# Hybrid layer: indexed sparse attention, pooling, memory attention, mixture of experts

A Trainium2 kernel in raw Bass, and a series of changes to it. Each change is traced through the code, then its result is given.

The front part projects 256 rows through split weight blocks, runs three branches, merges them and routes each row to 4 of 32 experts. The expert loop then runs `rounds` times over groups of 8 experts, each handling up to 64 gathered rows. In it the tensor engine does the gathers, the up and down matmuls and the transposes. The vector engine builds `sel_slot`, `put`, `hot` and the activation products, and the scalar engine copies transposed PSUM banks back to SBUF. Hand-overs between these three engines are semaphore counts that grow by a fixed amount per expert, and bank 5 serves both as `PUT_BANK` and as `DOWN_BANK`.

## The inputs

The reference program's inputs, by name, type and shape:

~~~text
x: float32 [1, 256, 1024]
mem: float32 [1, 256, 1024]
norm_mix_g: float32 [1, 1024]
w_in: float32 [1, 1024, 2632]
w_gate: float32 [1, 1024, 3072]
b_gate: float32 [1, 3072]
w_proj_attn: float32 [1, 512, 1024]
w_proj_pool: float32 [1, 256, 1024]
w_proj_mem: float32 [1, 256, 1024]
pool_w_group: float32 [1, 4, 64, 64]
pool_scale: float32 [1, 256]
mem_norm_g: float32 [1, 1024]
w_mem_kv: float32 [1, 1024, 512]
w_out: float32 [1, 1024, 1024]
norm_ffn_g: float32 [1, 1024]
w_router: float32 [1, 1024, 32]
b_router: float32 [1, 32]
w_up: float32 [1, 32, 1024, 2048]
b_up: float32 [1, 32, 2048]
w_down: float32 [1, 32, 1024, 1024]
b_down: float32 [1, 32, 1024]
norm_final_g: float32 [1024]
~~~

## The kernel

This version passes the check below. Parts that the changes do not touch are left out, as marked.

~~~python
from contextlib import ExitStack
import concourse.bass as bass
from concourse import mybir
F32 = mybir.dt.float32
BF16 = mybir.dt.bfloat16
F32R = mybir.dt.float32r
I32 = mybir.dt.int32
ALU = mybir.AluOpType
ACT = mybir.ActivationFunctionType
AX = mybir.AxisListType
P = 128
S = 256
B = S // P
D = 1024
KC = D // P
M = 256
HEADS = 8
IHEADS = 8
MHEADS = 4
MPAIRS = MHEADS // 2
PAIRS = (MHEADS + HEADS) // 2
HD = 64
ROPE = 16
HALF = ROPE // 2
TOPK = S // 4
G = 4
NE = 32
TOP = 4
FE = 1024
EPS = 1e-6
ALPHA = 1.702
LIMIT = 7.0
SLOTS = 64
MAX_ROUNDS = S // SLOTS
BIG = 3.0e38
TAKEN = -3.4e38
UNSEL = -1.0e30
C_Q, C_K, C_V, C_IQ, C_IK, C_IW, C_U, C_QM = 0, 512, 1024, 1536, 2048, 2112, 2120, 2376
IN_W = 2632
A_W = C_QM - C_IK
GB = 2 * KC + 2
N_CONST = 9
RING_SLOTS = 4
RS = 4096
FRONT = ["A", "IQ", "Q", "K", "V", "QM", "KV", "G0", "G1", "G2", "G3", "G4", "G5", "PA", "PPM", "O0", "O1"]
UP_W = 2 * FE
UP_CHUNKS = D // P
DOWN_W = 2 * D
DOWN_SLOTS = FE // P // 2
DOWN0 = UP_CHUNKS * UP_W
RING_W = DOWN0 + DOWN_SLOTS * DOWN_W
PIECE_W = 2 * UP_W
UP_PIECES = UP_CHUNKS // 2
DOWN_PIECES = DOWN_SLOTS // 2
PIECES = UP_PIECES + DOWN_PIECES
WSLOTS = 11
GROUP = 8
ROUND_SKIPS = ((), (2,), (1, 10), (3, 9), (3, 8))
SLOT_OF = [s for skips in ROUND_SKIPS for s in range(WSLOTS) if s not in skips]
USES = [SLOT_OF.count(s) for s in range(WSLOTS)]
USE_OF = [SLOT_OF[:m].count(s) for m, s in enumerate(SLOT_OF)]
PIECE_BEFORE = [max(n for n in range(-GROUP * PIECES, m) if SLOT_OF[n] == s) for m, s in enumerate(SLOT_OF)]
assert UP_W == DOWN_W and len(SLOT_OF) == GROUP * PIECES and NE % GROUP == 0 and SLOT_OF[:WSLOTS] == list(range(WSLOTS))
UNITS = [(name, "rows", j) for name in ("A", "IQ", "Q", "K", "V") for j in range(KC // 2)]
UNITS += [("QM", "cols", c) for c in range(2)]
# ... lines 66 to 68 left out
P_UNIT = UNITS.index(("P", "cols", 0))
O_UNIT = UNITS.index(("O0", "rows", 0))
assert FRONT.index("PPM") == FRONT.index("PA") + 1 and FRONT.index("PA") % RING_SLOTS < RING_SLOTS - 1
XE_BANK, PUT_BANK, ACT_BANK, DOWN_BANK, XET_BANK = 2, 5, 0, 5, 1
SUM_BANKS = (3, 4, 6, 7)
UNIT_SLOTS = 3
UNIT_W = 1024
# ... lines 76 to 106 left out
JOBS = psum_jobs()
FILLED = {name: n + 1 for n, (name, _) in enumerate(JOBS)}
BANK = {name: n % 8 for n, (name, _) in enumerate(JOBS)}
OWNER = dict(JOBS)
EMPTIED = {}
# ... lines 112 to 117 left out
LAST_USE = {"KV": FILLED["vm"]}
LAST_SPLIT = {name: n + 1 for n, (name, _, _) in enumerate(UNITS)}
# ... lines 120 to 133 left out
def hybrid_layer_kernel(nc, x, mem, w_in, w_gate, w_proj_attn, w_proj_pool, w_proj_mem, gains, pool_w_group,
# ... lines 135 to 137 left out
    with ctx:
        def sb(name, shape, dt=F32):
            return ctx.enter_context(nc.sbuf_tensor(name, shape, dt))
        def sem(name):
            return ctx.enter_context(nc.semaphore(name))
# ... lines 143 to 152 left out
        def at(name, shape, offset, dt=F32):
            return nc.alloc_sbuf_tensor_at(name, shape, dt, offset=offset)
        gm_at = nc.sbuf_base + (-nc.sbuf_base) % 32
        gm_area = sb("gm_area", [P, 3 * KC * S + B * D])
        gate_area = at("gate_area", [P, 3 * KC, S], gm_at)
        merged_parts = at("merged_parts", [P, 2, KC, S], gm_at, F32R)
        mem_at = gm_at + 4 * 3 * KC * S
# ... lines 160 to 208 left out
        def view(area, start, *dims):
            n = 1
            for d in dims:
                n *= d
            flat = area[:].rearrange("p a b -> p (a b)") if len(area.shape) == 3 else area[:]
            flat = flat[:, start:start + n]
            if len(dims) == 2:
                return flat.rearrange("p (a b) -> p a b", a=dims[0])
            if len(dims) == 3:
                return flat.rearrange("p (a b c) -> p a b c", a=dims[0], b=dims[1])
            return flat
        iq_s = view(gate_area, 0, B, 512)
        q_s = view(gate_area, 1024, B, 512)
        k_s = view(gate_area, 2048, B, 512)
        iqT = view(gate_area, 3072, 4, S)
        pool_a = view(gate_area, 4096, B, G, S)
        gates = gate_area
        qmT = view(xn_area, 0, 2, S)
        kmT = view(xn_area, 512, 2, M)
# ... lines 228 to 254 left out
        g2_bc = view(yl_area, 4 * S, D)
        glu = view(gate_area, 0, FE // 2)
        lin = view(gate_area, 512, FE // 2)
        sig = view(gate_area, 1024, FE // 2)
        act_s = lin
        xeT = view(gate_area, 2048, KC // 2, P)
        actT = view(gate_area, 2560, KC // 2, P)
        sel_slot = view(gate_area, 3072, B, SLOTS)
        put = view(gate_area, 3200, B, P)
        putT = view(gate_area, 3456, B, P)
        hot = view(gate_area, 3712, SLOTS // 2).bitcast(BF16)
        wslot = [ring[:, n * PIECE_W:(n + 1) * PIECE_W] for n in range(PIECES)]
        wslot += [view(qe_area, 0, PIECE_W), view(gm_area, 4096, PIECE_W), view(xv_area, 0, PIECE_W),
                  view(my_area, 0, PIECE_W), view(pl_area, 2 * S, PIECE_W)]
        y_s = view(pT_s, 0, D // 2)
        xe_s = view(pT_s, 0, D // 2)
        unused = xe_s.bitcast(BF16)
        gf_bc = wslot[SLOT_OF[GROUP * PIECES - PIECES]][:, 0:D]
        fin = mem_s
        psum = ctx.enter_context(nc.psum_tensor("psum", [P, 8, 512], F32))
# ... lines 275 to 283 left out
        bias_split = sem("bias_split")
        got_block = [sem(f"got_block{i}") for i in range(RING_SLOTS)]
        got_piece = [sem(f"got_piece{i}") for i in range(WSLOTS)]
        bank_filled = sem("bank_filled")
        act_emptied = sem("act_emptied")
        dve_emptied = sem("dve_emptied")
        merged_hi_ready = sem("merged_hi_ready")
        merged_lo_ready = sem("merged_lo_ready")
        emptied = {"act": act_emptied, "dve": dve_emptied, "mix": merged_lo_ready}
        ones_set = sem("ones_set")
        hi_ready = sem("hi_ready")
        lo_ready = sem("lo_ready")
        unit_used = sem("unit_used")
        xT_hi_ready = sem("xT_hi_ready")
        got_eps = sem("got_eps")
        inverse = sem("inverse")
        lin_ready = sem("lin_ready")
        squares = sem("squares")
        scaled = sem("scaled")
        roped = sem("roped")
        relu_used = sem("relu_used")
        max_ready = sem("max_ready")
        exp_ready = sem("exp_ready")
        p_ready = sem("p_ready")
        merged_ready = sem("merged_ready")
        parts_ready = sem("parts_ready")
        got_parts = sem("got_parts")
        route_max = sem("route_max")
        route_exp = sem("route_exp")
        selected = sem("selected")
        weighted = sem("weighted")
        last_squares = sem("last_squares")
        g_final = sem("g_final")
        route_done = sem("route_done")
        dve_own = sem("dve_own")
        act_own = sem("act_own")
        slots_ready = sem("slots_ready")
        put_ready = sem("put_ready")
        gathered = sem("gathered")
        xe_copied = sem("xe_copied")
        xe_turned = sem("xe_turned")
        xe_ready = sem("xe_ready")
        put_turned = sem("put_turned")
        putT_ready = sem("putT_ready")
        glu_done = sem("glu_done")
        up_done = sem("up_done")
        piece_used = sem("piece_used")
        glu_ready = sem("glu_ready")
        sig_ready = sem("sig_ready")
        act_ready = sem("act_ready")
        act_turned = sem("act_turned")
        actT_ready = sem("actT_ready")
        y_ready = sem("y_ready")
        put_done = sem("put_done")
        stored = sem("stored")
        block = ctx.enter_context(nc.Block())
        def ring_block(n, cols):
            s = (n % RING_SLOTS) * RS
            return ring[:, s:s + KC * cols].rearrange("p (k n) -> p k n", n=cols)
        def rows(w):
            return w.rearrange("(k p) n -> p k n", p=P)
        def unit_views(u):
            name, kind, j = UNITS[u]
            cols = {"A": A_W, "QM": 256, "P": D}.get(name, 512)
            w = ring_block(FRONT.index("PA" if name == "P" else name), cols)
            src = w[:, 2 * j:2 * j + 2, :] if kind == "rows" else w[:, :, j * P:(j + 1) * P]
            k, n = src.shape[1], src.shape[2]
            hi, lo = unit_hi[:, u % UNIT_SLOTS, 0:k * n], unit_lo[:, u % UNIT_SLOTS, 0:k * n]
            return src, hi.rearrange("p (k n) -> p k n", n=n), lo.rearrange("p (k n) -> p k n", n=n)
        def block_arrived(eng, name):
            n = FRONT.index(name)
            eng.wait_ge(got_block[n % RING_SLOTS], 16 * (n // RING_SLOTS + 1))
            return n
        def both_arrived(eng):
            block_arrived(eng, "PA")
            n = FRONT.index("PPM")
            eng.wait_ge(got_block[n % RING_SLOTS], 16 * (n // RING_SLOTS + 2))
        def bank(name):
            return psum[:, BANK[name], :]
        def rounds_of(eng):
            return nc.values_load(rounds_i[0:1, 0:1], engines=[eng.engine], min_val=1, max_val=MAX_ROUNDS)
        @block.sync
        def _(sp):
# ... lines 367 to 400 left out
            def load(e, n, slot):
                if n < UP_PIECES:
                    src_w = w_up[bass.ds(e, 1), n, :, :].rearrange("a p n -> (a p) n")
                else:
                    src_w = w_down[bass.ds(e, 1), n - UP_PIECES, :, :].rearrange("a p n -> (a p) n")
                sp.dma_start(wslot[slot], src_w).then_inc(got_piece[slot], 16)
            last = {n % RING_SLOTS: name for n, name in enumerate(FRONT)}
            def load_over(name):
                for q in range(RING_SLOTS):
                    if last[q] == name:
                        load(0, q, q)
# ... lines 412 to 437 left out
            def load_group(g, first):
                e0, n_group = g
                for m in range(first, GROUP * PIECES):
                    sp.wait_ge(piece_used, n_group * (GROUP * PIECES) + PIECE_BEFORE[m] + 1)
                    load(e0 + m // PIECES, m % PIECES, SLOT_OF[m])
            load_group((0, 0), WSLOTS)
            with sp.Fori(1, NE // GROUP) as g:
# ... lines 445 to 459 left out
        def _(pool):
            nc.gpsimd.memset(ones[:], 1.0).then_inc(ones_set, 1)
            for u in range(len(UNITS)):
                src, hi, lo = unit_views(u)
                pool.wait_ge(hi_ready, u + 1)
                nc.gpsimd.tensor_tensor(lo, src, hi.bitcast(F32), ALU.subtract).then_inc(lo_ready, 1)
        @block.scalar
        def _(act):
            own = [0]
            def link(ins):
                own[0] += 1
                ins.then_inc(act_own, 1)
                act.wait_ge(act_own, own[0])
            act.dma_start(ident[:], ident_c).then_inc(got_ident, 16)
            act.dma_start(graw[0:gains.shape[0], :], gains).then_inc(got_gains, 16)
            def squares_of(src, at, b, unused=None):
                return nc.scalar.activation(view(gate_area, 2048 + 1024 * b, D) if unused is None else unused, src[:, b, :],
                                            ACT.Square, accum_out=st[:, at + b:at + b + 1])
            def root(at):
                nc.scalar.activation(st[:, at + 4:at + 6], st[:, at:at + 2], ACT.Sqrt, bias=eps_s[:, 0:1],
                                     scale=1.0 / D).then_inc(squares, 1)
            def split(u):
                if u >= UNIT_SLOTS:
                    which, value = unit_read(u - UNIT_SLOTS)
                    act.wait_ge({"unit_used": unit_used, "bank_filled": bank_filled}[which], value)
                if u == 0 or UNITS[u][0] != UNITS[u - 1][0]:
                    if UNITS[u][0] == "P":
                        both_arrived(act)
                    else:
                        block_arrived(act, UNITS[u][0])
                src, hi, _ = unit_views(u)
                nc.scalar.activation(hi, src, ACT.Copy).then_inc(hi_ready, 1)
            act.wait_ge(got_eps, 1)
            nc.scalar.activation(warm[:], eps_s[:], ACT.Sqrt)
# ... lines 494 to 498 left out
            def empty(name):
                act.wait_ge(bank_filled, FILLED[name])
                return bank(name)
            act.wait_ge(dve_emptied, EMPTIED["gains"])
            for j in range(4):
                t = empty(("xT", j))
                for c in range(2):
                    k = 2 * j + c
                    ins = nc.scalar.activation(xT_hi[:, k, :], t[:, c * S:(c + 1) * S], ACT.Copy, scale=gT[:, k:k + 1])
                ins.then_inc(xT_hi_ready, 1)
                if j == 1:
                    split(0)
            for u in range(1, 4):
                split(u)
            split(4)
            act.wait_ge(got_mem, 16)
            squares_of(mem_s, 8, 0)
            link(squares_of(mem_s, 8, 1))
            root(8)
            for u in range(5, 11):
                split(u)
            def copy(name, dst, part=None):
                t = empty(name)
                src_ap = t if part is None else part(t)
                nc.scalar.activation(dst, src_ap, ACT.Copy).then_inc(act_emptied, 1)
            def pair(t):
                return t.rearrange("p (c s) -> p c s", c=2)
            for b in range(B):
                copy(("IQ", b), iq_s[:, b, :])
            for u in range(11, 15):
                split(u)
            for b in range(B):
                copy(("Q", b), q_s[:, b, :])
            for j in range(2):
                copy(("iqT", j), iqT[:, 2 * j:2 * j + 2, :], pair)
            copy("ikT", ikT, lambda t: t[:, 0:S])
            for u in range(15, 19):
                split(u)
            for b in range(B):
                copy(("K", b), k_s[:, b, :])
            for h in range(IHEADS):
                if h >= 2:
                    act.wait_ge(relu_used, h - 1)
                t = empty(("idx", h))
                nc.scalar.activation(relu_s[:, h % 2, :], t[:, 0:P + S], ACT.Relu, scale=HD ** -0.5)\
                  .then_inc(act_emptied, 1)
            nc.scalar.activation(warm[:], eps_s[:], ACT.Exp)
            act.wait_ge(bank_filled, FILLED["memT", 3])
            for q in range(4):
                rows_of = slice(NE * q, NE * (q + 1))
                act.dma_start(b_rows[rows_of, 0:512], b_up[0][:, 512 * q:512 * q + 512]).then_inc(got_bias, 16)
                act.dma_start(b_rows[rows_of, 512:768], b_down[0][:, 256 * q:256 * q + 256]).then_inc(got_bias, 16)
            for u in range(19, 23):
                split(u)
            for b in range(B):
                copy(("V", b), v_s[:, b, :])
            split(23)
            split(24)
            act.wait_ge(roped, 8)
            act.dma_start(wr_s, rows(w_router[0])).then_inc(got_router, 16)
            copy("qmT", qmT, pair)
            act.wait_ge(bank_filled, FILLED["vm"])
            copy("kmT", kmT, pair)
            copy("vm", vm_s, pair)
            for j in range(2):
                copy(("qT", j), qT[:, 2 * j:2 * j + 2, :], pair)
            for j in range(2):
                copy(("kT", j), kT[:, 2 * j:2 * j + 2, :], pair)
            link(nc.scalar.mul(gate_b[:], gT[:, GB:GB + 3 * KC], 0.5))
            def gate(m):
                t = empty(("gate", m))
                nc.scalar.activation(gates[:, m, :], t[:, 0:S], ACT.Tanh, bias=gate_b[:, m:m + 1], scale=0.5)\
                  .then_inc(act_emptied, 1)
                u = 22 + m + UNIT_SLOTS
                if u < len(UNITS):
                    split(u)
            def exps(n):
                act.wait_ge(max_ready, n + 1)
                if n >= 2:
                    act.wait_ge(bank_filled, FILLED["pT", n - 2])
                for b in range(B):
                    if n < MHEADS:
                        src_ap, w = bank(("sc", n))[:, b * M:(b + 1) * M], M
                    else:
                        src_ap, w = lg_s[:, n % 2, b * P:P + b * S], P * (b + 1)
# ... lines 584 to 592 left out
            def copy_pT(n):
                t = empty(("pT", n))
                if n >= 2:
                    act.wait_ge(bank_filled, FILLED["o", n // 2 - 1])
                if n < MHEADS:
                    nc.scalar.activation(pT_s[:, n % 2, :], t, ACT.Copy).then_inc(act_emptied, 1)
                else:
                    nc.scalar.activation(pT_s[:, n % 2, 0:S + P], t[:, 0:S + P], ACT.Copy).then_inc(act_emptied, 1)
            act.wait_ge(dve_emptied, EMPTIED["mix"])
            exps(0)
# ... lines 603 to 618 left out
            for f in range(KC):
                split(P_UNIT + UNIT_SLOTS + f)
                act.wait_ge(merged_ready, f + 1)
                nc.scalar.activation(merged_hi[:, f, :], bank(("br", f, 0))[:, 0:S], ACT.Copy)\
                  .then_inc(merged_hi_ready, 1)
            for u in range(O_UNIT + UNIT_SLOTS, len(UNITS)):
                split(u)
            def copy_x2T(b, hf):
                t = empty(("x2T", b, hf))
                nc.scalar.activation(x2T[:, 4 * hf:4 * hf + 4, b * P:(b + 1) * P],
                                     t.rearrange("p (k s) -> p k s", k=4), ACT.Copy).then_inc(act_emptied, 1)
            copy_x2T(0, 0)
            copy_x2T(1, 0)
# ... lines 632 to 637 left out
            root(16)
            copy_x2T(1, 1)
            act.wait_ge(route_max, 1)
            for b in range(B):
                ins = nc.scalar.activation(gex[:, b, :], rt[:, b, TOP:], ACT.Exp, bias=rsm[:, b:b + 1])
            ins.then_inc(route_exp, 1)
            def copy_gathered(i):
                act.wait_ge(gathered, i + 1)
                nc.scalar.activation(xe_s, psum[:, XE_BANK, :], ACT.Copy).then_inc(xe_copied, 1)
            def copy_xeT(i):
                act.wait_ge(xe_turned, i + 1)
                nc.scalar.activation(xeT, psum[:, XET_BANK, :].rearrange("p (q c) -> p q c", c=P), ACT.Copy)\
                  .then_inc(xe_ready, 1)
            copy_gathered(0)
            copy_xeT(0)
            act.wait_ge(route_done, 1)
            rounds = rounds_of(act)
            with act.Fori(0, rounds) as r:
                with act.Fori(0, NE // GROUP) as g:
                    for u in range(GROUP):
                        e = g * GROUP + u
                        i = r * NE + e
                        act.wait_ge(glu_ready, i + 1)
                        nc.scalar.activation(sig, glu, ACT.Sigmoid, scale=ALPHA).then_inc(sig_ready, 1)
                        copy_gathered(i + 1)
                        act.wait_ge(put_turned, i + 1)
                        nc.scalar.activation(putT, psum[:, PUT_BANK, 0:B * P].rearrange("p (b c) -> p b c", b=B),
                                             ACT.Copy).then_inc(putT_ready, 1)
                        act.wait_ge(act_turned, i + 1)
                        nc.scalar.activation(actT, psum[:, ACT_BANK, :].rearrange("p (q c) -> p q c", c=P), ACT.Copy)\
                          .then_inc(actT_ready, 1)
                        copy_xeT(i + 1)
            nc.scalar.activation(warm[:], eps_s[:], ACT.Sqrt)
            for b in range(B):
                act.wait_ge(put_done, 2 * (b + 1))
                both = psum[:, SUM_BANKS[2 * b]:SUM_BANKS[2 * b] + 2, :].rearrange("p a n -> p (a n)")
                nc.scalar.activation(view(gate_area, 0, D), both, ACT.Square,
                                     accum_out=st[:, 24 + b:25 + b]).then_inc(last_squares, 1)
                act.wait_ge(last_squares, b + 1)
                nc.scalar.activation(st[:, 28 + b:29 + b], st[:, 24 + b:25 + b], ACT.Sqrt, bias=eps_s[:, 0:1],
                                     scale=1.0 / D).then_inc(squares, 1)
        @block.vector
        def _(dve):
            own = [0]
            def link(ins):
                own[0] += 1
                ins.then_inc(dve_own, 1)
                dve.wait_ge(dve_own, own[0])
            nc.vector.memset(eps_s[:], EPS).then_inc(got_eps, 1)
            def inverse_rms(at, count):
                dve.wait_ge(squares, count)
                nc.vector.reciprocal(st[:, at + 6:at + 8], st[:, at + 4:at + 6]).then_inc(inverse, 1)
                dve.wait_ge(inverse, count)
            def scale_rows(dst, src, at, count):
                inverse_rms(at, count)
                for b in range(B):
                    nc.vector.tensor_scalar(dst[:, b, :], src[:, b, :], st[:, at + 6 + b:at + 7 + b], None, ALU.mult)\
                      .then_inc(scaled, 1)
            def empty(name):
                dve.wait_ge(bank_filled, FILLED[name])
                return bank(name)
            t = empty("gains")
            nc.vector.tensor_copy(gT[:, 0:gains.shape[0]], t[:, 0:gains.shape[0]]).then_inc(dve_emptied, 1)
            scale_rows(xn_area, h_s, 0, 1)
            for j in range(4):
                t = empty(("xT", j))
                dve.wait_ge(xT_hi_ready, j + 1)
                for c in range(2):
                    k = 2 * j + c
# ... lines 707 to 769 left out
            def take_top(b, first, n):
                cols = slice(b * P, P + b * S)
                for _ in range(first, first + n):
                    link(nc.vector.max(out=top8[:, b, :], in_=idx[:, cols]))
                    link(nc.vector.match_replace(out=idx[:, cols], in_to_replace=top8[:, b, :], in_values=idx[:, cols],
                                                 imm_value=TAKEN))
                if first + n == TOPK // 8:
                    link(nc.vector.tensor_scalar(bias[:, cols], idx[:, cols], (TAKEN - BIG) / 2, UNSEL, ALU.is_gt,
                                                 ALU.mult))
                    d = slice(2 * b * P, (2 * b + 1) * P)
                    link(nc.vector.tensor_tensor(bias[:, d], bias[:, d], causal[:], ALU.add))
# ... lines 781 to 789 left out
            def bias_parts():
                dve.wait_ge(got_bias, 8 * 16)
                link(nc.vector.tensor_copy(b_split[0], b_rows))
                link(nc.vector.tensor_tensor(b_rows, b_rows, b_split[0], ALU.subtract))
                link(nc.vector.tensor_copy(b_split[1], b_rows))
                link(nc.vector.tensor_tensor(b_rows, b_rows, b_split[1], ALU.subtract))
                nc.vector.tensor_copy(b_split[2], b_rows).then_inc(bias_split, 1)
                nc.vector.tensor_copy(expert_b[:], expert_f[:]).then_inc(parts_ready, 1)
# ... lines 798 to 817 left out
            def normalise(n):
                dve.wait_ge(exp_ready, n + 1)
                link(nc.vector.reciprocal(sm[:, n % 2, 4:6], sm[:, n % 2, 2:4]))
                for b in range(B):
                    w = M if n < MHEADS else P * (b + 1)
                    ins = nc.vector.tensor_scalar(p_s[:, n % 2, b * S:b * S + w], p_s[:, n % 2, b * S:b * S + w],
                                                  sm[:, n % 2, 4 + b:5 + b], None, ALU.mult)
                ins.then_inc(p_ready, 1)
            def take_o(m):
                t = empty(("o", m))
                name, c = ("mem", m) if m < MPAIRS else ("attn", m - MPAIRS)
                hi, lo = (y[:, c, :] for y in y_parts[name])
                link(nc.vector.tensor_copy(hi, t[:, 0:S]))
                nc.vector.tensor_tensor(lo, t[:, 0:S], hi.bitcast(F32), ALU.subtract).then_inc(dve_emptied, 1)
# ... lines 832 to 848 left out
            def take_merged_lo(f):
                dve.wait_ge(merged_hi_ready, f + 1)
                nc.vector.tensor_tensor(merged_lo[f], bank(("br", f, 0))[:, 0:S], merged_hi[:, f, :].bitcast(F32),
                                        ALU.subtract).then_inc(merged_lo_ready, 1)
# ... lines 853 to 906 left out
            def gather_columns(e, n):
                if n is not None:
                    dve.wait_ge(gathered, n)
                for b in range(B):
                    ins = nc.vector.tensor_scalar(sel_slot[:, b, :], iota[:, 0:SLOTS], posm[:, b, bass.ds(e, 1)],
                                                  st[:, 22 + b:23 + b], ALU.is_equal, ALU.mult)
                ins.then_inc(slots_ready, 1)
            t = empty("pos")
            pos = t[:, 0:B * NE].rearrange("p (b e) -> p b e", b=B)
            nc.vector.scalar_tensor_tensor(out=posm[:, :, 0:NE], in0=pos, scalar=1.0, in1=sel[:], op0=ALU.add,
                                           op1=ALU.mult).then_inc(dve_emptied, 1)
            dve.wait_ge(dve_emptied, EMPTIED["pos"])
            link(nc.vector.tensor_scalar(posm[:, :, 0:NE], posm[:, :, 0:NE], -1.0, None, ALU.add))
            gather_columns(0, None)
            nc.vector.tensor_scalar(rt8[:, 0, 0:MAX_ROUNDS], iota[:, 0:MAX_ROUNDS], float(SLOTS), None, ALU.mult)
            t = empty("total")
            nc.vector.reduce_max(rsm[:, 6:7], t[:, 0:NE], AX.X).then_inc(dve_emptied, 1)
            dve.wait_ge(dve_emptied, EMPTIED["total"])
            nc.vector.tensor_scalar(posm[:, :, NE:NE + 1], posm[:, :, 0:1], -float(SLOTS), None, ALU.add)
            link(nc.vector.tensor_scalar(rt8[:, 1, 0:MAX_ROUNDS], rt8[:, 0, 0:MAX_ROUNDS], rsm[:, 6:7], None,
                                         ALU.is_lt))
            link(nc.vector.reduce_sum(rsm[:, 7:8], rt8[:, 1, 0:MAX_ROUNDS], AX.X))
            nc.vector.tensor_copy(rounds_i[:, :], rsm[0:1, 7:8]).then_inc(route_done, 1)
            nc.vector.memset(putT, 0.0).then_inc(putT_ready, 1)
            dve.wait_ge(xe_turned, 1)
            nc.vector.memset(y_s, 0.0).then_inc(y_ready, 1)
            dve.wait_ge(route_done, 1)
            rounds = rounds_of(dve)
            link_base = own[0]
            with dve.Fori(0, rounds) as r:
                with dve.Fori(0, NE // GROUP) as g:
                    for u in range(GROUP):
                        e = g * GROUP + u
                        i = r * NE + e
                        gather_columns(e + 1, i + 1)
                        for b in range(B):
                            nc.vector.tensor_scalar(put[:, b, :], iota[:], posm[:, b, bass.ds(e, 1)],
                                                    gts[:, b, bass.ds(e, 1)], ALU.is_equal, ALU.mult)
                        nc.vector.tensor_copy(hot[0:96, :], expert_b[:, bass.ds(e, 1)].to_broadcast([96, SLOTS]))\
                          .then_inc(put_ready, 1)
                        dve.wait_ge(glu_done, i + 1)
                        nc.vector.tensor_scalar(glu, psum[:, 0, :], LIMIT, None, ALU.min).then_inc(glu_ready, 1)
                        dve.wait_ge(up_done, i + 1)
                        nc.vector.tensor_scalar(lin, psum[:, 1, :], LIMIT, -LIMIT, ALU.min, ALU.max).then_inc(lin_ready, 1)
                        dve.wait_ge(lin_ready, 2 * i + 1)
                        nc.vector.scalar_tensor_tensor(out=lin, in0=lin, scalar=1.0, in1=glu, op0=ALU.add, op1=ALU.mult)\
                          .then_inc(lin_ready, 1)
                        dve.wait_ge(sig_ready, i + 1)
                        dve.wait_ge(lin_ready, 2 * i + 2)
                        nc.vector.tensor_tensor(act_s, lin, sig, ALU.mult).then_inc(act_ready, 1)
                        dve.wait_ge(piece_used, PIECES * (i + 1))
                        nc.vector.tensor_copy(y_s, psum[:, DOWN_BANK, :]).then_inc(y_ready, 1)
                nc.vector.tensor_scalar(posm[:], posm[:], -float(SLOTS), None, ALU.add).then_inc(dve_own, 1)
                dve.wait_ge(dve_own, link_base + r + 1)
            for b in range(B):
                dve.wait_ge(squares, 4 + b)
                nc.vector.reciprocal(st[:, 30 + b:31 + b], st[:, 28 + b:29 + b]).then_inc(inverse, 1)
                dve.wait_ge(inverse, 4 + b)
                dve.wait_ge(put_done, 2 * (b + 1))
                dve.wait_ge(got_late, 32)
                for hf in range(2):
                    cols = slice(hf * 512, hf * 512 + 512)
                    nc.vector.scalar_tensor_tensor(out=fin[:, b, cols], in0=psum[:, SUM_BANKS[2 * b + hf], :],
                                                   scalar=st[:, 30 + b:31 + b], in1=gf_bc[:, cols], op0=ALU.mult,
                                                   op1=ALU.mult).then_inc(g_final, 1)
        @block.tensor
        def _(pe):
            def fill(name):
                n = FILLED[name] - 1
                if n >= 8:
                    prev, who = JOBS[n - 8]
                    pe.wait_ge(emptied[who], EMPTIED[prev])
                return bank(name)
            def done(ins):
                ins.then_inc(bank_filled, 1)
            def keep_busy(t, count):
                for _ in range(count):
                    nc.tensor.matmul(t[:, 3 * P:4 * P], ones[:], ones[:], start=True, stop=True)
            pe.wait_ge(ones_set, 1)
            keep_busy(psum[:, 7, :], 11)
            pe.wait_ge(got_ident, 16)
            pe.wait_ge(got_gains, 16)
            t = fill("gains")
            n = gains.shape[0]
            done(nc.tensor.transpose(t[:, 0:n], graw[0:n, :], ident[0:n, 0:n]))
            def transposes(kind, src, count_sem, count):
                for j in range(4):
# ... lines 994 to 1001 left out
                    done(ins)
            keep_busy(psum[:, 7, :], 9)
            transposes("xT", xn_area, scaled, 1)
            n_unit = [0]
            def next_unit():
                u = n_unit[0]
                n_unit[0] += 1
                pe.wait_ge(lo_ready, u + 1)
                return unit_views(u)[1:]
            def three_passes(t, lhs, rhs, first, last):
                for n, (a, b) in enumerate(((0, 0), (0, 1), (1, 0))):
                    ins = nc.tensor.matmul(t, lhs[a], rhs[b], start=(first and n == 0), stop=(last and n == 2))
                return ins
# ... lines 1015 to 1048 left out
            def causal_scores(t, qt, kt):
                parts = (slice(0, HD), slice(HD, P))
                for i, part in enumerate(parts):
                    nc.tensor.matmul(t[i][:, 0:P], qt[part, 0:P], kt[part, 0:P], start=True, stop=True)
                for i, part in enumerate(parts):
                    done(nc.tensor.matmul(t[i][:, P:P + S], qt[part, P:S], kt[part, 0:S], start=True, stop=True))
# ... lines 1055 to 1074 left out
            def project_T(t, w, col0, rhs, chunks):
                for c in range(chunks):
                    for k in range(KC):
                        ins = nc.tensor.matmul(t[:, c * S:(c + 1) * S], w[:, k, col0 + c * P:col0 + (c + 1) * P],
                                               rhs[:, k, :], start=(k == 0), stop=(k == KC - 1))
                return ins
            def chunk_T(t, last_of_job):
                hi, lo = next_unit()
                for k in range(KC):
                    ins = three_passes(t, (hi[:, k, :], lo[:, k, :]), (xT_hi[:, k, :], xT_lo[:, k, :]), k == 0,
                                       k == KC - 1)
                ins.then_inc(bank_filled if last_of_job else unit_used, 1)
# ... lines 1087 to 1144 left out
            def gate(m):
                chunk_T(fill(("gate", m))[:, 0:S], True)
# ... lines 1147 to 1190 left out
            def turn_h(b, hf):
                t = fill(("x2T", b, hf))
                pe.wait_ge(scaled, 2 * B + 2 * hf + b + 1)
                for c in range(4):
                    k = 4 * hf + c
                    ins = nc.tensor.transpose(t[:, c * P:(c + 1) * P], xn2[:, b, k * P:(k + 1) * P], ident[:])
                done(ins)
            def logits(b, hf):
                pe.wait_ge(act_emptied, EMPTIED["x2T", b, hf])
                for k in range(4 * hf, 4 * hf + 4):
                    ins = nc.tensor.matmul(t_logits[:, b * NE:(b + 1) * NE], x2T[:, k, b * P:(b + 1) * P], wr_s[:, k, :],
                                           start=(b == 0 and k == 0), stop=(b == B - 1 and k == KC - 1))
                return ins
# ... lines 1204 to 1223 left out
            def bank_free(n):
                last = [name for name, _ in JOBS if BANK[name] == n][-1]
                pe.wait_ge(emptied[OWNER[last]], EMPTIED[last])
            def begin_sum(b):
                for hf in range(2):
                    bank_free(SUM_BANKS[2 * b + hf])
                    pe.wait_ge(dve_emptied, EMPTIED["out", b, hf])
                    nc.tensor.matmul(psum[:, SUM_BANKS[2 * b + hf], :], ident[:], h_s[:, b, hf * 512:hf * 512 + 512],
                                     start=True, stop=False)
            begin_sum(0)
# ... lines 1234 to 1241 left out
            def gather(n):
                pe.wait_ge(slots_ready, n + 1)
                for b in range(B):
                    for hf in range(2):
                        ins = nc.tensor.matmul(psum[hf * SLOTS:(hf + 1) * SLOTS, XE_BANK, :], sel_slot[:, b, :],
                                               xn2[:, b, hf * 512:hf * 512 + 512], start=(b == 0), stop=(b == B - 1))
                ins.then_inc(gathered, 1)
            def turn_gathered(n):
                pe.wait_ge(xe_copied, n + 1)
                for q in range(KC // 2):
                    ins = nc.tensor.transpose(psum[:, XET_BANK, q * P:(q + 1) * P], xe_s[:, q * P:(q + 1) * P], ident[:])
                ins.then_inc(xe_turned, 1)
            def put_back(n, last=False):
                pe.wait_ge(y_ready, n + 1)
                pe.wait_ge(putT_ready, n + 1)
                for j in range(4):
                    b, hf = j // 2, j % 2
                    part = slice(hf * SLOTS, (hf + 1) * SLOTS)
                    ins = nc.tensor.matmul(psum[:, SUM_BANKS[j], :], putT[part, b, :], y_s[part, :], start=False, stop=last)
                    if last:
                        ins.then_inc(put_done, 1)
            bank_free(XE_BANK)
            gather(0)
            bank_free(XET_BANK)
            keep_busy(psum[:, XET_BANK, :], 3)
            turn_gathered(0)
            pe.wait_ge(dve_emptied, EMPTIED["total"])
# ... lines 1269 to 1274 left out
            def piece(u, n, n_group):
                m = u * PIECES + n
                s = SLOT_OF[m]
                pe.wait_ge(got_piece[s], 16 * (n_group * USES[s] + USE_OF[m] + 1))
                return wslot[s]
            with pe.Fori(0, rounds) as r:
                with pe.Fori(0, NE // GROUP) as g:
                    n_group = r * (NE // GROUP) + g
                    for u in range(GROUP):
# ... lines 1284 to 1287 left out
                        for k in range(UP_CHUNKS):
# ... lines 1289 to 1291 left out
                            for c in range(2):
                                for lo, col in tiles:
                                    at = col + FE * c
                                    lhsT = xeT[:, k % 4, (k // 4) * SLOTS:(k // 4 + 1) * SLOTS]
                                    ins = nc.tensor.matmul(psum[lo:lo + SLOTS, c, :], lhsT, w[:, at:at + 512],
                                                           start=(k == 0), stop=False)
                                if k == UP_CHUNKS - 1:
                                    if c == 1:
                                        ins.then_inc(piece_used, 1)
                                    else:
                                        pe.wait_ge(put_ready, i + 1)
                                    for lo, col in tiles:
                                        at = col + FE * c
                                        bias_ins = nc.tensor.matmul(psum[lo:lo + SLOTS, c, :], hot[0:96, :],
                                                                    b_part[0:96, at:at + 512], start=False, stop=True)
                                    bias_ins.then_inc(up_done if c == 1 else glu_done, 1)
                            if k % 2 == 1 and k < UP_CHUNKS - 1:
                                ins.then_inc(piece_used, 1)
                        gather(i + 1)
                        for b in range(B):
                            ins = nc.tensor.transpose(psum[:, PUT_BANK, b * P:(b + 1) * P], put[:, b, :], ident[:])
                        ins.then_inc(put_turned, 1)
                        pe.wait_ge(act_ready, i + 1)
                        for q in range(KC // 2):
                            ins = nc.tensor.transpose(psum[:, ACT_BANK, q * P:(q + 1) * P], act_s[:, q * P:(q + 1) * P],
                                                      ident[:])
                        ins.then_inc(act_turned, 1)
                        turn_gathered(i + 1)
                        pe.wait_ge(actT_ready, i + 1)
                        for j in range(DOWN_SLOTS):
                            w = piece(u, UP_PIECES + j // 2, n_group)[:, j % 2 * DOWN_W:(j % 2 + 1) * DOWN_W]
                            for t_ in range(2):
                                for c in range(2):
                                    at = t_ * D + 512 * c
                                    f = 2 * j + t_
                                    lhsT = actT[:, f % 4, (f // 4) * SLOTS:(f // 4 + 1) * SLOTS]
                                    ins = nc.tensor.matmul(psum[c * SLOTS:(c + 1) * SLOTS, DOWN_BANK, :], lhsT,
                                                           w[:, at:at + 512], start=(f == 0), stop=(f == KC - 1))
                            if j % 2 == 1:
                                ins.then_inc(piece_used, 1)
                            if j == 0:
                                for c in range(2):
                                    at = UP_W + 512 * c
                                    nc.tensor.matmul(psum[c * SLOTS:(c + 1) * SLOTS, DOWN_BANK, :], hot[0:96, :],
                                                     b_part[0:96, at:at + 512], start=False, stop=False)
            put_back(NE * rounds, True)
def shape_constants():
    import numpy as np
    f = np.float32
    iota = np.tile(np.arange(SLOTS, dtype=f), (P, P // SLOTS))
# ... lines 1342 to 1353 left out
    expert = np.tile(np.eye(NE, dtype=f), (3, 1))
    return {"ident": np.eye(P, dtype=f), "iota": iota, "before": before, "causal": causal, "rope": rope,
            "pool": pool, "expert": expert}
_INS = ["x", "mem", "w_in", "w_gate", "w_proj_attn", "w_proj_pool", "w_proj_mem", "gains", "pool_w_group", "w_mem_kv",
        "w_out", "norm_ffn_g", "w_router", "b_router", "w_up", "b_up", "w_down", "b_down", "norm_final_g",
        "c_ident", "c_iota", "c_before", "c_causal", "c_rope", "c_pool", "c_expert"]
def kernel(**inputs):
# ... lines 1361 to 1375 left out
    for name in _INS:
        a = data[name]
        arrays[f"in_{name}"] = a
        args.append(nc.dram_tensor(f"in_{name}", a.shape, mybir.dt.from_np(a.dtype), kind="ExternalInput").ap())
    args.append(nc.dram_tensor("out_0", (1, S, D), F32, kind="ExternalOutput").ap())
# ... lines 1381 to 1384 left out
~~~

## The check

Each version is built for the chip and then run in the instruction-level simulator with its race detector on. The run must end, and the outputs must be finite and agree with the reference within bounds. A version can fail by a data race (a PSUM bank conflict among them), a semaphore race, a deadlock, NaN or inf, wrong values, a read of memory that it has not written, or a refusal by the build. The simulator fills memory that was never written with NaN and refuses most reads of bytes that still belong to an earlier tile.

## Change 1, to the kernel above

~~~diff
--- before.py
+++ after.py
@@ -667,6 +667,8 @@
                         nc.scalar.activation(actT, psum[:, ACT_BANK, :].rearrange("p (q c) -> p q c", c=P), ACT.Copy)\
                           .then_inc(actT_ready, 1)
                         copy_xeT(i + 1)
+                        act.wait_ge(piece_used, PIECES * (i + 1))
+                        nc.scalar.activation(y_s, psum[:, DOWN_BANK, :], ACT.Copy).then_inc(y_ready, 1)
             nc.scalar.activation(warm[:], eps_s[:], ACT.Sqrt)
             for b in range(B):
                 act.wait_ge(put_done, 2 * (b + 1))
@@ -939,6 +941,7 @@
                         e = g * GROUP + u
                         i = r * NE + e
                         gather_columns(e + 1, i + 1)
+                        dve.wait_ge(y_ready, i + 1)
                         for b in range(B):
                             nc.vector.tensor_scalar(put[:, b, :], iota[:], posm[:, b, bass.ds(e, 1)],
                                                     gts[:, b, bass.ds(e, 1)], ALU.is_equal, ALU.mult)
@@ -954,8 +957,6 @@
                         dve.wait_ge(sig_ready, i + 1)
                         dve.wait_ge(lin_ready, 2 * i + 2)
                         nc.vector.tensor_tensor(act_s, lin, sig, ALU.mult).then_inc(act_ready, 1)
-                        dve.wait_ge(piece_used, PIECES * (i + 1))
-                        nc.vector.tensor_copy(y_s, psum[:, DOWN_BANK, :]).then_inc(y_ready, 1)
                 nc.vector.tensor_scalar(posm[:], posm[:], -float(SLOTS), None, ALU.add).then_inc(dve_own, 1)
                 dve.wait_ge(dve_own, link_base + r + 1)
             for b in range(B):
~~~

The copy of `DOWN_BANK` into `y_s` moves from the vector engine to the scalar engine, and the vector engine waits on `y_ready` before it writes `put`. Two things are to be checked: whether `put` and `hot` are rewritten only after the tensor engine's last reads of them, and whether the transposes into `PUT_BANK`, the same bank, start only after the scalar copy has read it.

`put` is read by the transposes into `PUT_BANK`, and `hot` by the bias matmuls at `k == UP_CHUNKS - 1` and `j == 0`. All stand before their expert's sixth `piece_used`, at `j == 3`. Matmuls complete in program order (the Trainium skill, page "TensorE: Matmul & The Clock Gate"). The scalar copy of expert i - 1 waits for 6 * i and then increments `y_ready`. The memset gives 1 and experts 0 to i - 1 give i, so `dve.wait_ge(y_ready, i + 1)` passes after that copy, and the writes of `put` and `hot` follow. Expert i - 1 needs `slots_ready` i + 1 and `act_ready` i, both issued by the vector engine before this wait, so no circle closes there.

The transposes of expert i stand behind `pe.wait_ge(put_ready, i + 1)`. That increment sits on the `hot` copy, itself behind the `y_ready` wait, so bank 5 has been read before it is refilled. In the expert loop the vector engine no longer touches that bank. The last `put_back` awaits 32 * `rounds` + 1, exactly the increments made.

Verdict: it passes the check.

Result: the version passed the check.

## Change 2, on top of change 1

~~~diff
--- before.py
+++ after.py
@@ -673,7 +673,7 @@
             for b in range(B):
                 act.wait_ge(put_done, 2 * (b + 1))
                 both = psum[:, SUM_BANKS[2 * b]:SUM_BANKS[2 * b] + 2, :].rearrange("p a n -> p (a n)")
-                nc.scalar.activation(view(gate_area, 0, D), both, ACT.Square,
+                nc.scalar.activation(view(gate_area, 2048 + 1024 * b, D), both, ACT.Square,
                                      accum_out=st[:, 24 + b:25 + b]).then_inc(last_squares, 1)
                 act.wait_ge(last_squares, b + 1)
                 nc.scalar.activation(st[:, 28 + b:29 + b], st[:, 24 + b:25 + b], ACT.Sqrt, bias=eps_s[:, 0:1],
~~~

The final `ACT.Square` activations write their elementwise output to `gate_area` from `2048 + 1024 * b` instead of from 0. Two things are to be checked: whether the wait on `put_done` orders each activation after all accesses to `xeT`, `actT`, `sel_slot`, `put`, `putT` and `hot` that it overwrites, and whether the new ranges stay clear of data still to be read, such as `gf_bc`.

`put_back(NE * rounds, True)` adds 1 to `put_done` on each of four matmuls, and the activations wait for 2 and 4. Matmuls complete in program order, so all tensor engine reads of `xeT`, `actT`, `sel_slot`, `put` and `hot` are over at 2. `putT` is read by those four matmuls and lies in the range written at 4. The tensor engine had awaited the writers too: `slots_ready`, `put_ready`, `putT_ready` and `actT_ready`. The last `copy_xeT` is followed on the scalar queue by the `y_s` copy. That queue is a strict FIFO (the Trainium skill, page "TensorE: Matmul & The Clock Gate"), and `put_back` awaits that copy's `y_ready`, 32 * `rounds` + 1.

The new ranges are 2048 to 3071 and 3072 to 4095. `wslot[7]` begins at 4096 of `gm_area`, and `mem_at` lies 6144 floats past `gm_at`. `gf_bc` uses `SLOT_OF[42]`, which is 4: a slice of `ring` that holds weights while `xeT` is live, so it is clear of these ranges. The sums go to `st`.

Verdict: it passes the check.

Result: the version passed the check.

## Change 3, on top of change 2

~~~diff
--- before.py
+++ after.py
@@ -941,7 +941,6 @@
                         e = g * GROUP + u
                         i = r * NE + e
                         gather_columns(e + 1, i + 1)
-                        dve.wait_ge(y_ready, i + 1)
                         for b in range(B):
                             nc.vector.tensor_scalar(put[:, b, :], iota[:], posm[:, b, bass.ds(e, 1)],
                                                     gts[:, b, bass.ds(e, 1)], ALU.is_equal, ALU.mult)
~~~

The vector engine's wait on `y_ready` between `gather_columns` and the writes of `put` is removed, while the scalar engine still makes the `y_s` copy. Two things are to be checked: whether the remaining waits hold the writes of `put` and `hot` until the tensor engine has read the previous expert's values, and whether `PUT_BANK` is refilled only after the scalar engine has copied `DOWN_BANK` out.

In expert 0 the tensor engine runs `gather(1)`, then the transposes that read `put[:, 0, :]` and `put[:, 1, :]`. `gathered` is 1 from `gather(0)` and 2 from `gather(1)`. In expert 1 the vector engine calls `gather_columns(e + 1, 2)`, whose wait is `gathered` 2, and goes straight on to write `put[:, 0, :]`. Its waits in expert 0 were `gathered` 1, `glu_done`, `up_done`, `sig_ready` and `lin_ready`. `sig_ready` stands behind `glu_ready`, `lin_ready` is the vector engine's own, and the others mark points before the transposes. The vector engine therefore knows that `gather(1)` has finished and nothing about the transpose right behind it. The write of `put[:, 0, :]` races with that transpose's read.

`hot` is exposed too: expert 0's matmul at `j == 0` reads it after `actT_ready`, and the vector engine rewrites it unawaited. `put` is met first because its writes stand before the `hot` copy.

The refill of `PUT_BANK` stands behind `pe.wait_ge(put_ready, i + 1)`. That increment is on the `hot` copy and no longer implies the `DOWN_BANK` copy, but `put_back(i)`, which stands before these transposes on the tensor engine, awaits `y_ready` i + 1, so bank 5 is still refilled only after that copy.

Verdict: it fails with a data race.

Result: the version failed with a data race.

~~~text
RaceCondition: Single-core race (core 0)
WRITE(gate_area_53) without proper synchronization with prior op READ(gate_area_53) which is PE instruction #1479, but this WRITE is only synchronized with PE instructions through #1478.
Prior Instruction I-4645 :  PE Matmult out=[dt.float32@psum_set+2560:[[4096, 128], [1, 128]]] in=[dt.float32@ident_set:[[128, 128], [1, 128]], dt.float32@gate_area_53_set+3200:[[6144, 128], [1, 128]]] start_tensor_calc=True stop_tensor_calc=True is_transpose=True tile_size=(128, 128) tile_position=(0, 0) 
[cut]
~~~
